# A change to a kernel

A Trainium2 kernel in Tile. Each change is traced through the code before it is run; then its result is given, and at the end why.

## The inputs

From the reference program:

~~~python
D_MODEL = 1024
BATCH = 1
SEQ = 256
DEPTH = 2
GRID_W = 64
CTX_LEN = 256
HEAD_DIM = 64
ATTN_WIDTH = D_MODEL // 2
N_HEADS = ATTN_WIDTH // HEAD_DIM
KV_HEADS = N_HEADS // 4
Q_PER_KV = N_HEADS // KV_HEADS
KV_WIDTH = KV_HEADS * HEAD_DIM
WINDOW = 128
ATTN_BLOCK = WINDOW
ATTN_SCALE = HEAD_DIM ** -0.5
ROPE_BASE = 10000.0
ROPE_PAIRS = HEAD_DIM // 4
SSM_WIDTH = D_MODEL // 4
SSM_GROUP = 16
SSM_GROUPS = SSM_WIDTH // SSM_GROUP
SSM_STATE = 64
LOG_DT_MIN = math.log(1e-3)
LOG_DT_MAX = math.log(1e-1)
CONV_WIDTH = D_MODEL // 4
CONV_K = 3
MIX_WIDTH = ATTN_WIDTH + SSM_WIDTH + CONV_WIDTH
Q_END = ATTN_WIDTH
K_END = Q_END + KV_WIDTH
V_END = K_END + KV_WIDTH
U_END = V_END + SSM_WIDTH
GB_END = U_END + CONV_WIDTH
GC_END = GB_END + CONV_WIDTH
IN_COLS = GC_END + CONV_WIDTH
SPLITS = (Q_END, K_END, V_END, U_END, GB_END, GC_END)
D_FF = ((8 * D_MODEL // 3 + 127) // 128) * 128
MACARON = 0.5
N_MOD = 9
EPS = 1e-6
NEG_INF = -1e30
~~~

The reference program's inputs, by name, type and shape:

~~~text
x: float32 [1, 256, 1024]
c: float32 [1, 1024]
ctx: float32 [1, 256, 1024]
c_ctx: float32 [1024]
w_ada: float32 [2, 1024, 9216]
b_ada: float32 [2, 9216]
norm_pre: float32 [2, 3, 1024]
norm_post: float32 [2, 3, 1024]
ffn_w_gate: float32 [2, 2, 1024, 2816]
ffn_w_up: float32 [2, 2, 1024, 2816]
ffn_w_down: float32 [2, 2, 2816, 1024]
w_in: float32 [2, 1024, 1792]
w_out: float32 [2, 1024, 1024]
attn_sink: float32 [2, 8]
ssm_lambda_re: float32 [2, 2, 16, 64]
ssm_lambda_im: float32 [2, 2, 16, 64]
ssm_log_step: float32 [2, 2, 16]
ssm_b_re: float32 [2, 2, 16, 64, 16]
ssm_b_im: float32 [2, 2, 16, 64, 16]
ssm_c_re: float32 [2, 2, 16, 16, 64]
ssm_c_im: float32 [2, 2, 16, 16, 64]
ssm_d: float32 [2, 256]
ssm_w_glu: float32 [2, 256, 256]
ssm_b_glu: float32 [2, 256]
conv_w: float32 [2, 3, 256]
~~~

## The kernel

This version passes the check below. Parts that the changes do not touch are left out, as marked.

~~~python
import math
from contextlib import ExitStack, contextmanager
import concourse.bass as bass
import concourse.tile as tile
from concourse import mybir
from concourse._compat import with_exitstack
F32 = mybir.dt.float32
F32R = mybir.dt.float32r
BF16 = mybir.dt.bfloat16
I32 = mybir.dt.int32
AF = mybir.ActivationFunctionType
OP = mybir.AluOpType
AX = mybir.AxisListType
PSUM = bass.MemoryType.PSUM
ENG = mybir.EngineType
NOSYNC = mybir.DependencyInfo(mybir.DependencyClass.NoSync, mybir.DependencyReason.DATA)
DRAM = bass.MemoryType.DRAM
D = 1024
KD = 8
NF = 22
NL = 2
SEQ = 256
CTX = 256
T = 512
EPS = 1e-6
SCALE = 64 ** -0.5
CH = 8
FGROUPS = (tuple(range(0, 5)), tuple(range(5, 10)), tuple(range(10, 15)), tuple(range(15, 22)))
RF = -27.0 / 1024
MAGIC_ROUND = 12582912.0
RAW = 4
WB = 6
FIRST = 3
SKEW_IN = 4
SLOTS = 39
ORDERED = (ENG.DVE, ENG.Activation, ENG.Pool, ENG.SP)
PO = (0, 1)
PI = (0, 1)
IP = ((), ())
KPAIRS = ((4, 5), (0, 1), (2, 6), (7, 3))
LP = (0, 1)
LT = 4
QSPLIT = (True, False)
PROG = (
    "q1 t10 u t10 U v t8 s0 t12 t8 t9 q0 q3 t11 k t12 s1 S2 w2 t9 t13 t11 t13 o0 S0 S5 T2 b0 q2 o1 V2 T5 w1 S1 b1 "
    "T0 w0 V5 S8 V0 T1 S11 e000 e050 e040 S3 T8 e210 e250 e100 e150 e140 V1 e110 e010 V8 w3 g S4 T11 e220 e120 e260 "
    "e060 e020 e340 e320 e160 e360 e270 e070 e170 w4 T3 V11 w5 T4 e370 e350 e300 e200 e130 e030 y10 e400 e240 y00 "
    "e330 S6 e310 e440 e470 e430 e410 e420 e450 V3 y30 e460 S7 e230 e550 y20 e500 T6 w7 e570 w6 e510 y40 e630 e660 "
    "e750 e540 e520 S10 e720 e740 e650 T7 e560 e760 e770 e700 S9 V6 e640 e730 e620 V4 e741 e610 e600 e771 e711 T9 "
    "e710 e670 e530 e611 y50 e751 V7 T10 e721 e361 y60 e621 e541 e701 y70 e651 e761 x0 z W1 V10 V9 e551 e601 e671 z "
    "e571 e631 e521 e731 e511 e561 e461 e661 e371 e641 e421 e201 y61 e241 W0 e341 e411 e531 e441 e301 e221 e431 "
    "e401 e451 e311 e471 e501 e331 z e131 e321 e121 e351 e251 e271 y71 e231 e261 e001 e211 y41 y51 z e161 e011 e151 "
    "e101 y31 e171 y21 e111 e141 y11 e021 e051 e071 e031 e041 e061 y01 x1",
    "t10 t8 S0 u t10 U S1 s0 r r t9 r r t8 r t12 v t12 t9 T0 S3 s1 S2 t11 T1 t11 V0 t13 t13 r r S4 r o0 S5 T2 S6 V1 "
    "o1 b0 r T4 V2 T3 V4 r b1 T5 S7 V5 r V3 T6 e001 e105 r e104 e011 e004 e100 r T7 e005 e002 e014 e101 e000 e012 g "
    "V7 r V6 e016 e006 e013 e017 e007 e015 e003 e107 e010 x0 e115 e102 e103 e114 e106 e112 e111 e117 e116 e113 e110 "
    "x1",
)
QP = ()
LPF = 4
TORD = (ENG.Activation, ENG.DVE)
UD = ((1, 0),)
UP = (1, 3, 5, 7)
KORD = (0, 4, 1, 5, 2, 6, 3, 7)
DTA = (5.1, 7.0, 6.64)
YB = (2.2, 2.9, 12.6)
YP = (45.0, 8.0, 4.12, 5.43, 8.37, 8.88, 12.75)
YS = ((6.42, 1.34, 4.28, 18.82, 6.31, 3.09, 0.29, 3.43, 7.65), (6.0, 2.0, 4.0, 16.0, 16.0, 4.0, 2.0, 4.0, 8.0))
YA = (1.0, 5.0, 0.1)
ND = 3
NDL = 2
FD = 1
class Trunk:
    def __init__(self, ctx, tc, a, out):
        self.tc, self.nc, self.a, self.out = tc, tc.nc, a, out
        self.n = 0
        self.streams = []
        self.pause = False
        P = lambda name, bufs, **k: ctx.enter_context(tc.tile_pool(name=name, bufs=bufs, **k))
        self.const = P("const", 1)
        self.slots = P("slots", SLOTS)
        self.small = P("small", 2)
        self.wpool = P("w", WB)
        self.mm = P("mm", 6, space=PSUM)
        self.ms = P("ms", 2, space=PSUM)
        self.dram = P("dram", 1, space=DRAM)
    def nm(self, s):
        self.n += 1
        return f"{s}_{self.n}"
    def slot(self, s="s", dt=F32, shape=(128, 512)):
        return self.slots.tile(list(shape), dt, name=self.nm(s), tag="s")
    def ps(self, s="p"):
        return self.mm.tile([128, 512], F32, name=self.nm(s), tag="mm")
    def pm(self, s="m"):
        return self.ms.tile([128, 512], F32, name=self.nm(s), tag="ms")
    def cst(self, name, shape, dt=F32):
        return self.const.tile(list(shape), dt, name=name)
    def tiny(self, s, w, dt=F32):
        return self.small.tile([128, w], dt, name=self.nm(s), tag=f"t_{s}_{w}_{dt}")
    def carve(self, s, w, dt=F32):
        if not self.scratch:
            t = self.slot("scr")
            self.scratch = [t[:, i * w:(i + 1) * w] for i in range(512 // w)]
        t = self.scratch.pop()
        return t if dt == F32 else t.bitcast(dt)
    def wraw(self, src, cols=1024):
        w = self.wpool.tile([128, 1024], F32, name=self.nm("wr"), tag="wr", bufs=RAW)
        self.nc.sync.dma_start(w[:, :cols], src)
        return w
    def wsplit(self, src, cols=1024, pool=False):
        nc = self.nc
        w = self.wraw(src, cols)
        h = self.wpool.tile([128, 1024], F32R, name=self.nm("wh"), tag="wh")
        nc.scalar.activation(h[:, :cols], w[:, :cols], AF.Copy)
        lo = self.wpool.tile([128, 1024], F32R, name=self.nm("wl"), tag="wl")
        eng = nc.gpsimd if pool else nc.vector
        eng.tensor_tensor(lo[:, :cols], w[:, :cols], h.bitcast(F32)[:, :cols], op=OP.subtract)
        return h, lo
    def split(self, x, lo, hi, pool=False):
        nc = self.nc
        xh = self.slot("xh", F32R)
        nc.scalar.activation(xh[:, lo:hi], x[:, lo:hi], AF.Copy)
        xl = self.slot("xl", F32R)
        (nc.gpsimd if pool else nc.vector).tensor_tensor(xl[:, lo:hi], x[:, lo:hi], xh.bitcast(F32)[:, lo:hi], op=OP.subtract)
        return xh, xl
    def mm3(self, p, w, acts, lo, hi, ks=None, start=True, stop=True, o=None):
        nc = self.nc
        o = lo if o is None else o
        po = p[:, o:o + hi - lo]
        wh, wl = w
        last = len(acts) - 1
        for i, (xh, xl) in enumerate(acts):
            k = ks[i] if ks else i
            c = slice(k * 128, k * 128 + 128)
            mm = lambda a_, x_, st, sp: nc.tensor.matmul(po, a_[:, c], x_[:, lo:hi], start=st, stop=sp,
                                                         skip_group_check=True)
            mm(wh, xh, start and i == 0, False)
            mm(wh, xl, False, False)
            mm(wl, xh, False, stop and i == last)
            self.tick(3 * (hi - lo) / 2370)
    def side(self, *gens, low=False):
        q = [list(gens), 0.0, 0.0, low]
        self.streams.append(q)
        return q
    def advance(self, q):
        while q[0]:
            try:
                q[2] = next(q[0][0])
                q[1] = 0.0
                return
            except StopIteration:
                q[0].pop(0)
        if q in self.streams:
            self.streams.remove(q)
    def tick(self, dt):
        for q in list(self.streams):
            if self.pause and q[3]:
                continue
            q[1] += dt
            if q[1] >= q[2]:
                self.advance(q)
    def drain(self, q):
        while q[0]:
            self.advance(q)
# ... lines 165 to 212 left out
    def conditioning(self):
        for s in range(2):
            self.nc.sync.dma_start(self.sb[:, s], self.a["cvec"][s:s + 1, :].to_broadcast([128, D]))
            self.nc.scalar.activation(self.sb[:, s], self.sb[:, s], AF.Silu)
    def ada_dot(self, w, l, m, b, s):
        self.nc.vector.scalar_tensor_tensor(self.junk, w, 1.0, self.sb[:, s], op0=OP.mult, op1=OP.mult,
                                            accum_out=self.mod[l][:, m, b, s:s + 1])
    def ada_end(self, l, m, bs, src=None):
# ... lines 221 to 223 left out
        mod = self.mod[l][:, m, bs]
        col = lambda x: x[:, bs, None].to_broadcast([128, n, 2])
        o = self.gs[l][s_][:, bs] if m % 3 == 1 else mod
        mod = mod if src is None else src
# ... lines 228 to 238 left out
    def ada(self, l, m, dt):
        first = 1 if l == NL - 1 and m >= 5 else 0
        if first:
            self.nc.gpsimd.memset(self.mod[l][:, m], 0.0)
        for b in range(KD):
            w = self.wraw(self.a["w_ada"][l, m, b])
            for s in range(first, 2):
                self.ada_dot(w, l, m, b, s)
            yield dt
        self.ada_end(l, m, slice(0, KD))
        yield 0.1
    def rstd_bcast(self, parts, lo, hi):
        nc = self.nc
        nb = (hi - lo) // 128
        p = parts if not isinstance(parts, tuple) else self.colsum(None, parts[0], lo, hi, True, False)
        if isinstance(parts, tuple):
            self.colsum(p, parts[1], lo, hi, False, True)
        v = self.tiny("v", 4)[:, :nb]
        nc.vector.tensor_scalar(v, p[:, :nb], 1.0 / (D * RF), EPS, op0=OP.mult, op1=OP.add)
# ... lines 258 to 294 left out
        return rb, (p[:, :256], p[:, 256:], rb[:, 256:])
    def colsum(self, p, t, lo, hi, first, last):
        p = p or self.pm("ss")
        for b in range((hi - lo) // 128):
            self.nc.tensor.matmul(p[:, b:b + 1], t[:, lo + b * 128:lo + (b + 1) * 128], self.rf[:, 0:1],
                                  start=first and b == 0, stop=last, skip_group_check=True)
        return p
    def square_acc(self, acc, src, n, lo, hi, last, sq):
        nc = self.nc
        if n == 0:
            nc.scalar.activation(acc[:, lo:hi], src[:, lo:hi], AF.Square)
        elif n == KD - 1:
            nc.scalar.activation(last[:, lo:hi], src[:, lo:hi], AF.Square)
        else:
            nc.scalar.activation(sq, src[:, lo:hi], AF.Square)
            nc.vector.tensor_tensor(acc[:, lo:hi], acc[:, lo:hi], sq, op=OP.add)
# ... lines 311 to 327 left out
    def newH(self):
        return [(self.slot("hh", F32R), self.slot("hl", F32R)) for _ in range(KD)]
# ... lines 330 to 361 left out
    def rows(self):
        nc = self.nc
        l = NL - 1
        for i in range(2):
            p = self.pm("pr")
            nc.tensor.matmul(p[:KD, :128], self.pv[l][i + 1][:, :, 1], self.ident, start=True, stop=True)
            t = self.slots.tile([128, 512], F32, name=self.nm("bt"), tag="bt", bufs=2)[:KD, :128]
            nc.scalar.activation(t, p[:KD, :128], AF.Copy)
            dr = self.dram.tile([KD, 128], F32, name=self.nm("pvr"))
# ... lines 371 to 390 left out
    def tail(self, t, y, i, U=None):
# ... lines 392 to 430 left out
    def mmr(self, p, act, w, t, o, start, stop):
        c = slice(CTX + t * 128, CTX + t * 128 + 128)
        (xh, xl), (wh, wl) = act, w
        mm = lambda x_, a_, st, sp: self.nc.tensor.matmul(p, x_[:, c], a_[:, o:o + 512], start=st, stop=sp,
                                                          skip_group_check=True)
        mm(xh, wh, start, False)
        mm(xl, wh, False, False)
        mm(xh, wl, False, stop)
    def ffn_last(self, U, pend):
        nc, a = self.nc, self.a
# ... lines 441 to 443 left out
        def glu(f, p):
            G[f] = self.slot("xh", F32R), self.slot("xl", F32R)
            gh, gl = G[f]
            g = self.slot("g")[:, lo:]
            u = p[:, 256:]
            nc.scalar.activation(g, p[:, :256], AF.Silu)
            nc.vector.tensor_tensor(u, g, u, op=OP.mult)
            nc.scalar.activation(gh[:, lo:], u, AF.Copy)
            nc.vector.tensor_tensor(gl[:, lo:], u, gh.bitcast(F32)[:, lo:], op=OP.subtract)
        def weights(f):
            return [self.wsplit(a["wgu"][l, 1, i, f], pool=i in LP or f < LPF) for i in range(2)]
        def down(f, t, h):
            if not y:
                y.extend([self.ps("yr") for _ in range(2)] for _ in range(2))
            if f not in wd:
                wd[f] = self.wsplit(a["wdr"][f], pool=2 in LP)
            self.mmr(y[t][h], G[f], wd[f], t, h * 512, f == 0, f == NF - 1)
        W = []
        for f in range(2):
            for i, tag in enumerate(("wh", "wl")):
                w = self.wpool.tile([128, 1024], F32, name=self.nm("wf"), tag=tag)
# ... lines 465 to 480 left out
        H = self.newH()
# ... lines 482 to 503 left out
    def skewed(self, units, H, pend, done):
        W = {}
        for i, (span, q) in enumerate(pend):
            self.drain(q)
            lo, hi, s = span
            use = [n for n, u in enumerate(units) if s in u[1]]
            have = list(W)[-(WB // 2):] if i else []
            use = [n for n in have[::-1] if n in use] + [n for n in use if n not in have]
            first = use[:2]
            for n in first:
                if n not in have:
                    W[n] = units[n][0]()
            ps = [self.ps("sk") for _ in first]
            for k in range(KD):
# ... lines 518 to 522 left out
            for n in use[2:]:
                if n not in have:
                    W[n] = units[n][0]()
                p = self.ps("sk")
                for h, w in enumerate(W[n]):
                    self.mm3(p, w, H, lo, hi, None, h == 0, True, h * 256)
                done(n, p, span)
    def ffn(self, l, j, H, pend, nxt, order=None):
# ... lines 531 to 534 left out
        for gi, fs in enumerate(FGROUPS):
            G = {}
            def glu(f, pg, pu, lo, hi, late=False):
                if f not in G:
                    G[f] = self.slot("xh", F32R), self.slot("xl", F32R)
                gh, gl = G[f]
                g = (self.own("tbb1") if late else self.slot("g"))[:, lo:hi]
                nc.scalar.activation(g, pg, AF.Silu)
                nc.vector.tensor_tensor(pu, g, pu, op=OP.mult)
                nc.scalar.activation(gh[:, lo:hi], pu, AF.Copy)
                nc.vector.tensor_tensor(gl[:, lo:hi], pu, gh.bitcast(F32)[:, lo:hi], op=OP.subtract)
            def weights(f, pool=True):
                return [self.wsplit(a["wgu"][l, j, i, f], pool=pool and i in PI) for i in range(2)]
            def gate_up(f, ws, lo, hi, late=False):
                ps = [self.ps("pgu") for _ in range(2)]
                for p, w in zip(ps, ws):
                    self.mm3(p, w, H, lo, hi)
                glu(f, ps[0][:, lo:hi], ps[1][:, lo:hi], lo, hi, late)
            rest = fs
            if gi == 0 and not isinstance(pend, list):
                rest = fs[FIRST:]
                new = lambda s: self.wpool.tile([128, 1024], F32R, name=self.nm(s), tag=s)
# ... lines 557 to 567 left out
            elif gi == 0:
                rest = fs[SKEW_IN:]
                units = [(lambda f=f: weights(f), (0, 1)) for f in fs[:SKEW_IN]]
                self.skewed(units, H, pend, lambda n, p, span: glu(fs[n], p[:, :256], p[:, 256:], *span[:2]))
            if gi == 0:
                self.pause = False
            for f in rest:
                ws = weights(f, gi == 0 and f != fs[FIRST] * FD)
# ... lines 576 to 582 left out
            def evac(d, lo, hi, c=0):
                if gi == 0:
                    nc.scalar.activation(y[d][:, lo:hi], pd[d][:, lo:hi], AF.Copy)
                else:
                    nc.vector.tensor_tensor(y[d][:, lo:hi], y[d][:, lo:hi], pd[d][:, lo:hi], op=OP.add)
                if lastg:
                    self.square_acc(yacc, y[d], c, lo, hi, ysq, pd[d][:, lo:hi])
            def down(d):
                return self.wsplit(a["wd"][2 * l + j, d, :, fs[0] * 128:(fs[-1] + 1) * 128], n * 128,
                                   pool=lastg and d % 2 in PO)
            def downs(ds, lo, hi):
                for ks in (range(n - 1), range(n - 1, n)):
                    for d in ds:
                        if not ks.start:
                            if d not in wd:
                                wd[d] = down(d)
                            pd[d] = self.ps("pd")
                        self.mm3(pd[d], wd[d], acts[ks.start:ks.stop], lo, hi, ks, ks.start == 0, ks.stop == n)
            if not lastg:
                downs(range(ND), 0, T)
# ... lines 603 to 607 left out
            H2 = self.newH()
            yacc, ysq = (self.own("tvv", 2) for _ in range(2))
            for q in [q for q in self.streams if q[3]]:
                self.drain(q)
# ... lines 612 to 629 left out
    def own(self, tag, bufs=1):
        return self.slots.tile([128, 512], F32, name=self.nm(tag), tag=tag, bufs=bufs)
# ... lines 632 to 654 left out
    def ssm_params(self):
# ... lines 656 to 679 left out
        pw = self.wpool.tile([128, 1024], F32, name=self.nm("pw"), tag="wr", bufs=RAW)[:, :2 * 9 * w]
# ... lines 681 to 722 left out
        self.pw = [self.dram.tile([128, 512], F32, name=self.nm("pw")) for _ in range(2)]
# ... lines 724 to 728 left out
        for _ in range(2):
            v.tensor_tensor(self.m8, self.m8, self.m8, op=OP.mult)
        u8 = self.un
        for _ in range(3):
# ... lines 733 to 742 left out
        def like(x):
            if len(x.shape) == 3:
                return x.rearrange("p (a b) -> p a b", a=orr.shape[1])
            return x
# ... lines 747 to 753 left out
    def ssm_tables(self, l):
        nc, a, g = self.nc, self.a, self.nc.gpsimd
        dr = lambda s, n=1024: self.dram.tile([128, n], F32, name=self.nm(s))
        tb = self.own
        for gh in range(2):
            self.M[l, gh] = dr("M")
# ... lines 760 to 803 left out
        zd = self.dram.tile([256, 240], F32, name=self.nm("Z"))
        for gq in range(4):
            gs = slice(4 * gq, 4 * gq + 4)
            ws = slice(4 * gq, 4 * gq + 4)
            VV = []
# ... lines 809 to 893 left out
    def ssm_chunks1(self, u):
        nc = self.nc
        ut = []
        for half in range(2):
            t = self.wpool.tile([128, 1024], F32, name=self.nm("ut"), tag="wr", bufs=RAW)
# ... lines 899 to 911 left out
    def ssm_chunks2(self, ut):
        nc = self.nc
        U = []
# ... lines 915 to 927 left out
    def ssm_states(self, l, gh, U):
        nc = self.nc
        v = nc.vector
        E, pe = [], []
        for ri in range(2):
            w = self.wraw(self.W[l, gh, ri])
            p = self.ps("pe")
            for i in range(8):
                for d in range(2):
                    hf = slice(64 * d, 64 * d + 64)
                    nc.tensor.matmul(p[hf, i * 64:(i + 1) * 64], w[:, i * 128 + 64 * d:i * 128 + 64 * d + 64],
                                     U[8 * gh + i][:, 64 * d:64 * d + 64], start=True, stop=True,
                                     skip_group_check=True, tile_position=(0, 64 * d))
            e = self.own("tx", 2)
            nc.scalar.activation(e, p, AF.Copy)
            E.append(e)
            pe.append(p)
        R = []
        for i in range(3):
            r = self.own("tvv", 2) if i < 2 else self.own("tt")
            nc.sync.dma_start(r, self.R[l, gh, i])
            R.append(r)
        co, si, rho = R
        tt = [self.own("tw"), self.own("tz")]
        X = [self.own("tc"), self.own("tpw")]
        for i in range(2):
            nc.gpsimd.tensor_tensor(tt[i], E[1 - i], si, op=OP.mult)
        for i, o in enumerate((OP.add, OP.subtract)):
            v.tensor_tensor(pe[i], pe[i], co, op=OP.mult)
            v.tensor_tensor(X[i], pe[i], tt[i], op=o)
        Y = [self.own(f"tbb{i}") for i in range(2)]
        for i in range(2):
            v.tensor_tensor_scan(Y[i], rho, X[i], 0.0, op0=OP.mult, op1=OP.add)
        S = [self.slot("S") for _ in range(2)]
        z = lambda x: x.rearrange("p (g c) -> p g c", c=64)
        f, r = slice(0, 64), slice(64, 128)
        for i, o, tags in ((1, OP.add, ("tw", "tz")), (0, OP.subtract, ("tc", "tpw"))):
            tt = [self.own(t) for t in tags]
            nc.gpsimd.tensor_tensor(tt[1], Y[1 - i], si, op=OP.mult)
            v.tensor_tensor(tt[0], Y[i], co, op=OP.mult)
            s, t0, t1 = z(S[i]), z(tt[0]), z(tt[1])
            v.memset(s[f, :, 0:1], 0.0)
            v.memset(s[r, :, 31:32], 0.0)
            v.tensor_tensor(s[f, :, 1:64], t0[f, :, 0:63], t1[f, :, 0:63], op=o)
            v.tensor_tensor(s[r, :, 30::-1], t0[r, :, 0:31], t1[r, :, 0:31], op=o)
            v.tensor_tensor(s[r, :, 63:31:-1], t0[r, :, 31:63], t1[r, :, 31:63], op=o)
        return S
    def ssm_out(self, l, gh, U, S, lo):
        nc = self.nc
        cl = lo // CH
        n = 64 - cl
        m = self.wraw(self.M[l, gh])
        vt = [self.wraw(self.V[l, gh, ri]) for ri in range(2)]
        yt = self.wpool.tile([128, 1024], F32, name=self.nm("yt"), tag="wr", bufs=RAW)
        ng, r = 128 // n, 8 * n // 128
        p = self.ps("py")
        for k in range(r):
            for i in range(3):
                for q in range(ng):
                    g = q * r + k
                    u = S[i - 1][:, g * 64 + cl:g * 64 + 64] if i else U[8 * gh + g][:, cl:64]
                    nc.tensor.matmul(p[n * q:n * q + n, k * 128:k * 128 + 128], u,
                                     (vt[i - 1] if i else m)[:, g * 128:g * 128 + 128], start=i == 0, stop=i == 2,
                                     skip_group_check=True, tile_position=(0, n * q))
        o = yt[:, :128 * r].rearrange("p (j g h) -> p g j h", j=CH, g=r)
        pv = p[:, :128 * r].rearrange("p (g j h) -> p g j h", g=r, j=CH)
        nc.scalar.activation(o[:, :r // 2], pv[:, :r // 2], AF.Copy)
        nc.vector.tensor_copy(o[:, r // 2:], pv[:, r // 2:])
        return yt
    def ssm_back(self, yt, lo):
        nc = self.nc
        cl = lo // CH
        n = 64 - cl
        p = self.ps("pyt")
        pv = p.rearrange("p (c j) -> p c j", j=CH)
        for j in range(CH):
            for q in range(128 // n):
                c = slice(n * q, n * q + n)
                nc.tensor.matmul(pv[c, cl:, j], yt[c, j * n:j * n + n], self.ident[c, c], start=True, stop=True,
                                 skip_group_check=True, tile_position=(n * q, n * q))
        g = self.slot("gelu")[:, lo:]
        x = p[:, lo:]
        nc.scalar.activation(g, x, AF.Square, scale=math.sqrt(0.044715))
        nc.vector.scalar_tensor_tensor(g, g, 1.0, x, op0=OP.add, op1=OP.mult)
        nc.scalar.activation(g, g, AF.Tanh, scale=math.sqrt(2.0 / math.pi))
        nc.vector.scalar_tensor_tensor(g, g, 1.0, x, op0=OP.add, op1=OP.mult)
        return g
    def ssm_glu(self, l, G, cat, lo):
        nc = self.nc
        wg = self.slot("wglu")
        nc.sync.dma_start(wg, self.a["w_glu"][l])
        for half in range(2):
            p = self.ps("pglu")
            for k in range(2):
                nc.tensor.matmul(p[:, lo:], wg[:, k * 256 + half * 128:k * 256 + half * 128 + 128], G[k],
                                 start=k == 0, stop=k == 1)
            o = p[:, lo:]
            nc.scalar.activation(o, o, AF.Tanh, bias=self.misc[:, l, 16 + half:17 + half], scale=0.25)
            nc.vector.scalar_tensor_tensor(o, o, 1.0, G[half], op0=OP.add, op1=OP.mult)
            ch, cl = self.slot("xh", F32R), self.slot("xl", F32R)
            nc.scalar.activation(ch[:, lo:], o, AF.Copy, scale=0.25)
            nc.vector.scalar_tensor_tensor(cl[:, lo:], o, 0.25, ch.bitcast(F32)[:, lo:], op0=OP.mult, op1=OP.subtract)
            cat[6 + half] = ch, cl
    def attn_s(self, l, i, q, k, qt):
        nc = self.nc
        S = [self.ps("S") for _ in range(2)]
        for part in ((qt,) if qt is not None else (0, 1)):
            for ab in range(2):
                pr = slice(64 * ab, 64 * ab + 64)
                if qt is not None:
                    o, qo = S[ab], CTX + qt * 128
                else:
                    o, qo = S[ab][:, part * 256:part * 256 + 256], part * 128
                xy = ((0, 0), (1, 0), (0, 1)) if len(q) > 1 else ((0, 0),)
                for n, (x, y) in enumerate(xy):
                    nc.tensor.matmul(o, q[x][pr, qo:qo + 128], k[y][pr, :o.shape[1]], start=n == 0,
                                     stop=qt is None and n == len(xy) - 1, skip_group_check=True, tile_position=(64 * ab, 0))
        if qt is not None:
            c = 384 if qt == 0 else 256
            for ab in range(2):
                nc.tensor.matmul(S[ab][:, c:c + 128], self.identb, self.trib[:, qt], start=False, stop=True,
                                 skip_group_check=True)
        n = 1 if qt is not None else 2
        w = 512 // n
        mx = self.tiny("mx", 4)
        for ab in range(2):
            nc.vector.tensor_reduce(mx[:, n * ab:n * ab + n], S[ab].rearrange("p (n k) -> p n k", n=n), axis=AX.X,
                                    op=OP.max)
        sink = self.misc[:, l, 4 * i:4 * i + 2 * n] if n == 2 else self.misc[:, l, 4 * i:4 + 4 * i:2]
        cols = [slice(j, j + 1) for j in range(2 * n)]
        nm, es, sm = (self.tiny(t, 4) for t in ("nm", "es", "sm"))
        for c in cols:
            nc.vector.tensor_scalar(nm[:, c], mx[:, c], -SCALE, sink[:, c], op0=OP.mult, op1=OP.min)
        for c in cols:
            nc.vector.tensor_scalar(es[:, c], nm[:, c], sink[:, c], None, op0=OP.subtract)
        Pm = [self.slot("P") for _ in range(2)]
        part = lambda j: Pm[j // n][:, j % n * w:j % n * w + w]
        for j in range(2 * n):
            nc.scalar.activation(part(j), S[j // n][:, j % n * w:j % n * w + w], AF.Exp, bias=nm[:, j:j + 1],
                                 scale=SCALE, accum_out=sm[:, j:j + 1])
        nc.scalar.activation(es[:, :2 * n], es[:, :2 * n], AF.Exp)
        for c in cols:
            nc.vector.tensor_scalar(sm[:, c], sm[:, c], es[:, c], None, op0=OP.add)
        rd = self.tiny("rd", 4)[:, :2 * n]
        nc.vector.reciprocal(rd, sm[:, :2 * n])
        for j in range(2 * n):
            nc.scalar.activation(part(j), part(j), AF.Copy, scale=rd[:, j:j + 1])
        return Pm
    def attn_t(self, Pm, qt):
        nc = self.nc
        PT = []
        for ab in range(2):
            pt = self.pm("pt")
            for j in range(4):
                o = j if qt is not None else 2 * (j % 2) + j // 2
                nc.tensor.transpose(pt[:, o * 128:(o + 1) * 128], Pm[ab][:, j * 128:(j + 1) * 128], self.ident)
            t = self.slot("PT")
            if ab:
                nc.vector.tensor_copy(t, pt)
            else:
                nc.scalar.activation(t, pt, AF.Copy)
            PT.append(t)
        return PT
    def attn_pv(self, PT, vt, cat, i, qt):
        nc = self.nc
        O = self.ps("O")
        nk, w = (4, 128) if qt is not None else (2, 256)
        for kt in range(nk):
            for ab in range(2):
                pr = slice(64 * ab, 64 * ab + 64)
                nc.tensor.matmul(O[pr, :w], vt[:, kt * 128 + 64 * ab:kt * 128 + 64 * ab + 64],
                                 PT[ab][:, kt * w:(kt + 1) * w], start=kt == 0, stop=kt == nk - 1,
                                 skip_group_check=True, tile_position=(0, 64 * ab))
        ch, cl = cat[i]
        o = 0 if qt is None else CTX + qt * 128
        nc.scalar.activation(ch[:, o:o + w], O[:, :w], AF.Copy)
        nc.vector.tensor_tensor(cl[:, o:o + w], O[:, :w], ch.bitcast(F32)[:, o:o + w], op=OP.subtract)
    def mixer(self, l, H, pend, newH):
        nc, a = self.nc, self.a
        last = l == NL - 1
        both = self.spans
        lo = CTX if last else 0
        ev, cat = {}, {}
        def evac(t, p, lo, hi=T):
            if t not in ev:
                ev[t] = self.slot("wi")
            nc.scalar.activation(ev[t][:, lo:hi], p, AF.Copy)
        def rope(t):
            s = ev[t]
            sw = self.slot("sw")
            mask = [(i + 16) % 32 for i in range(32)]
            nc.vector.stream_shuffle(sw[:, 256:], s[:, 256:], mask)
            nc.gpsimd.tensor_tensor(sw[:, 256:], sw[:, 256:], self.ropec[:, 1], op=OP.mult)
            nc.gpsimd.tensor_tensor(s[:, 256:], s[:, 256:], self.ropec[:, 0], op=OP.mult)
            nc.gpsimd.tensor_tensor(s[:, 256:], s[:, 256:], sw[:, 256:], op=OP.add)
        pi = {}
        def tile_in(t):
            if t not in pi:
                pi[t] = self.ps("pw"), self.wsplit(a["w_in"][l, t], pool=t in IP[last])
                self.mm3(pi[t][0], pi[t][1], H[:4], lo, T, range(4), True, False)
                return
            p, w = pi.pop(t)
            self.mm3(p, w, H[4:], lo, T, range(4, 8), False, True)
            evac(t, p[:, lo:], lo)
            if t >= 12:
                conv(t - 12)
        def conv(h):
            z = ev[12 + h]
            cw = self.misc[:, l, 18 + 3 * h:21 + 3 * h]
            nc.gpsimd.tensor_tensor(z[:, lo:], z[:, lo:], ev[10 + h][:, lo:], op=OP.mult)
            o = self.slot("cv")
            nc.gpsimd.tensor_scalar(o[:, lo:], z[:, lo:], cw[:, 1:2], None, op0=OP.mult)
            for slo, shi, _ in (both[1:] if last else both):
                nc.vector.scalar_tensor_tensor(o[:, slo + 1:shi], z[:, slo:shi - 1], cw[:, 0:1], o[:, slo + 1:shi],
                                               op0=OP.mult, op1=OP.add)
                nc.vector.scalar_tensor_tensor(o[:, slo:shi - 1], z[:, slo + 1:shi], cw[:, 2:3], o[:, slo:shi - 1],
                                               op0=OP.mult, op1=OP.add)
            nc.gpsimd.tensor_tensor(o[:, lo:], o[:, lo:], ev[8 + h][:, lo:], op=OP.mult)
            cat[4 + h] = self.split(o, lo, T)
        units = [(lambda t=t: [self.wsplit(a["w_in"][l, t + i], pool=i in PI) for i in range(2)],
                  (1,) if last and t >= 4 else (0, 1)) for t in range(0, 8, 2)]
        def done(n, p, span):
            for h in range(2):
                t = 2 * n + h
                evac(t, p[:, h * 256:h * 256 + 256], span[0], span[1])
                if span[2] == 1 and (t == 2 or t >= 4):
                    rope(t)
        self.skewed(units, H, pend, done)
        u = [ev[0], ev[1]]
        U, ut, vt = [], [], self.slot("vt")
        def vtok():
            pv = self.pm("pvt")
            for tt in range(4):
                nc.tensor.transpose(pv[:, tt * 128:(tt + 1) * 128], ev[3][:, tt * 128:(tt + 1) * 128], self.ident)
            nc.scalar.activation(vt, pv, AF.Copy)
        S, yt, G = [], [], []
        for i in range(4):
            cat[i] = (self.slot("ch", F32R), self.slot("cl", F32R))
        if not last:
            y = [self.slot("y") for _ in range(KD)]
            yacc, ysq = self.slot("yacc"), self.slot("ysq")
        wo, po, ny, H2, out = {}, {}, ([], []), [], []
        def weight(d):
            wo[d] = self.wsplit(a["w_out"][l, d], pool=True)
        def part(d, k, s):
            lo, hi, _ = both[s]
            p, done = po.setdefault((d, s), ([], []))
            if not p:
                p.append(self.ps("po"))
            self.mm3(p[0], wo[d], [cat[k]], lo, hi, [k], not done, len(done) == KD - 1)
            done.append(k)
        def oevac(d, s):
            lo, hi, _ = both[s]
            p = po.pop((d, s))[0][0][:, lo:hi]
            nc.scalar.activation(y[d][:, lo:hi], p, AF.Copy)
            self.square_acc(yacc, y[d], len(ny[s]), lo, hi, ysq, p)
            ny[s].append(d)
        def bound(s):
            if not out:
                H2.extend(newH())
            g = self.boundary(y, (yacc, ysq), l, 1, both[s], (H2, l, 2))
            out.append((both[s], self.side(g) if s else [[g], 0.0, 0.0, False]))
            self.advance(out[s][1])
        qs, ks = {}, []
        def qsplit(i):
            qs[i] = self.split(ev[4 + i], lo, T, pool=i in QP)
        def ksplit():
            ks.extend(self.split(ev[2], 0, T))
        wr, yr, us, q = {}, {}, [], []
        def rows_out(t, h, k):
            i = [k in z for z in KPAIRS].index(True)
            if (h, i) not in wr:
                wr[h, i] = self.wsplit(a["w_outr"][h, i], pool=True)
            p, done = yr.setdefault((t, h), ([], []))
            if not p:
                p.append(self.ps("yr"))
            self.mmr(p[0], cat[k], wr[h, i], t, KPAIRS[i].index(k) * 512, not done, len(done) == KD - 1)
            done.append(k)
        def halves():
            return [us[d // 2][:, d % 2 * 256:d % 2 * 256 + 256] for d in range(KD)]
        def tail(t):
            if not us:
                us.extend(self.slot("u") for _ in range(KD // 2))
            q.append(self.tail(t, [yr[t, h][0][0] for h in range(2)], 0, halves()))
            for _ in range(2 - t):
                next(q[t])
        rows = self.rows() if last else None
        units = [(i, qt) for i in range(4) for qt in ((0, 1) if last else (0, 1, None))]
        P, PT = {}, {}
        def attn_s(n):
            i, qt = units[n]
            if not QSPLIT[last]:
                qs[i] = ev[4 + i],
            P[n] = self.attn_s(l, i, qs[i], ks if QSPLIT[last] else (ev[2],), qt)
        def early_out(n):
            if last:
                rows_out(n // 100, n // 10 % 10, n % 10)
            else:
                part(n // 100, n // 10 % 10, n % 10)
        steps = dict(
            t=tile_in, u=lambda n: ut.extend(self.ssm_chunks1(u)), U=lambda n: U.extend(self.ssm_chunks2(ut)),
            v=lambda n: vtok(), k=lambda n: ksplit(), q=qsplit,
            s=lambda n: S.append(self.ssm_states(l, n, U)), o=lambda n: yt.append(self.ssm_out(l, n, U, S[n], lo)),
            b=lambda n: G.append(self.ssm_back(yt[n], lo)), w=weight, r=lambda n: next(rows, None),
            g=lambda n: self.ssm_glu(l, G, cat, lo), e=early_out, x=tail if last else bound, S=attn_s,
            y=lambda n: oevac(n // 10, n % 10), z=lambda n: self.advance(out[0][1]), W=weight,
            T=lambda n: PT.update({n: self.attn_t(P.pop(n), units[n][1])}),
            V=lambda n: self.attn_pv(PT.pop(n), vt, cat, *units[n]))
        for step in PROG[last].split():
            steps[step[0]](int(step[1:] or 0))
        return (halves(), q) if last else (H2, out)
    @contextmanager
    def in_order(self, *engines):
        ins = self.nc.cur_bb.bb.instructions
        last = ins[-1]
        yield
        prev = {}
        for i in ins[next(k for k in reversed(range(len(ins))) if ins[k] is last) + 1:]:
            if i.engine in engines:
                if i.engine in prev:
                    self.tc.add_manual_dep(i, prev[i.engine], NOSYNC, reason="in_order")
                prev[i.engine] = i.name
    def first(self, H, ws):
        nc, a = self.nc, self.a
        g0, sh = self.gs[0][0], self.mod[0]
        cs = self.slot("cvp")
        nc.gpsimd.memset(cs[:, :256], 0.0)
        cv = cs[:, :256].rearrange("p (k s) -> p k s", k=KD)
        sel = cs[:, 256:258]
        nc.scalar.activation(self.cv, self.cv, AF.Silu)
        nc.vector.tensor_copy(cv[:, :, :2], self.cv)
        rows, xn = {}, {}
        def row(d, *ms):
            if d not in rows:
                rows[d] = self.ps("ad") if d < 2 else self.pm("ad")
            for m in ms or range(2):
                w = self.wraw(a["w_ada0"][d, m])
                for k in range(KD):
                    g = slice(k % 4 * 32, k % 4 * 32 + 32)
                    nc.tensor.matmul(rows[d][g, m * 128:m * 128 + 128], cv[:, k], w[:, k * 128:k * 128 + 128],
                                     start=k < 4, stop=k >= 4, skip_group_check=True, tile_position=(0, k % 4 * 32))
        acc = self.slot("xacc")
        for d in range(KD):
            sq = self.slot("xq") if d else acc
            nc.scalar.activation(sq, self.x[d], AF.Square)
            if d:
                nc.vector.tensor_tensor(acc, acc, sq, op=OP.add)
        row(0, 0)
        p = self.colsum(None, acc, 0, T, True, True)
        nc.vector.tensor_reduce(sel, self.ident.rearrange("p (i s) -> p s i", i=4)[:, :2], axis=AX.X, op=OP.add)
        nc.vector.tensor_copy(self.identb, self.ident)
        def copy(d):
            t = self.own("tx", 2)[:, :256]
            nc.scalar.activation(t, rows[d][:, :256], AF.Copy)
            rows[d] = rows[d], t
        def weights(lo, hi):
            for (h, l_), src in ws:
                w = self.slot("wr0")[:, :hi - lo]
                nc.sync.dma_start(w, src[:, lo:hi])
                nc.scalar.activation(h[:, lo:hi], w, AF.Copy)
                nc.gpsimd.tensor_tensor(l_[:, lo:hi], w, h.bitcast(F32)[:, lo:hi], op=OP.subtract)
        def norm(d):
            xn[d] = self.own(("tw", "tz", "tc")[d % 3])
            for lo, hi in ((0, CTX), (CTX, T)) if d == 0 else ((0, T),):
                nc.vector.tensor_tensor(xn[d][:, lo:hi], self.x[d][:, lo:hi], rb[:, lo:hi], op=OP.mult)
        def sums(d):
            p, t = rows.pop(d)
            o = p[:, None, 256:260]
            for m in range(2):
                nc.tensor.matmul(o[:, 0, 2 * m:2 * m + 2], t[:, m * 128:m * 128 + 128], sel, start=True, stop=True,
                                 skip_group_check=True)
            for m in (1, 0):
                self.ada_end(0, m, slice(d, d + 1), o[:, :, 2 * m:2 * m + 2])
        def out(d):
            xh, xl = H[d]
            h = self.slot("h32")
            for lo, hi, s in self.spans:
                g, b = g0[:, d, s:s + 1], sh[:, 0, d, s:s + 1]
                nc.scalar.activation(xh[:, lo:hi], xn[d][:, lo:hi], AF.Identity, bias=b, scale=g)
                nc.vector.tensor_scalar(h[:, lo:hi], xn[d][:, lo:hi], g, b, op0=OP.mult, op1=OP.add)
            nc.vector.tensor_tensor(xl, h, xh.bitcast(F32), op=OP.subtract)
        gen = self.rstd_bcast(p, 0, T)
        next(gen)
        row(0, 1)
        weights(0, 256)
        copy(0)
        bs = self.bada[:, :, 1::3]
        nc.vector.tensor_scalar(bs, bs, 1.0, None, op0=OP.add)
        sums(0)
        try:
            next(gen)
        except StopIteration as e:
            rb = e.value[0]
        norm(0)
        out(0)
        norm(1)
        row(1)
        copy(1)
        def between(d, n):
            if n == 1 and d < KD - 1:
                sums(d + 1)
                out(d + 1)
                if d < KD - 2:
                    norm(d + 2)
            if n == 4 and d < KD - 2:
                row(d + 2)
                copy(d + 2)
# ... lines 1335 to 1338 left out
        for d in range(KD):
            yield lambda n: between(d, n)
        self.conditioning()
    def run(self):
        self.setup()
        H = self.newH()
        pend = self.first
        self.pause = True
        for l in range(NL):
            last = l == NL - 1
            if l == 0:
                bg = [self.side(*[self.ada(0, m, DTA[0]) for m in (2, 3, 4, 5, 6, 7)], low=True),
                      self.side(self.ssm_params(), self.ssm_tables(0), low=True)]
            else:
                bg = [self.side(*[self.ada(1, m, DTA[2]) for m in (3, 4, 5, 6, 7, 8)], low=True)]
            H2, pend = self.ffn(l, 0, H, pend, (l, 1), self.spans[::-1] if last else None)
            for q in bg:
                self.drain(q)
            H3, pend = self.mixer(l, H2, pend, self.newH)
            if last:
                self.ffn_last(H3, pend)
            else:
# ... lines 1361 to 1366 left out
def trunk_kernel(ctx: ExitStack, tc: tile.TileContext, a, out):
    ctx.enter_context(tc.manual_schedule(engines={mybir.EngineType.PE}))
    Trunk(ctx, tc, a, out).run()
def _pack(i):
    import numpy as np
    f = lambda x: np.ascontiguousarray(np.asarray(x))
    i = {k: np.asarray(v) for k, v in i.items()}
    o = {}
# ... lines 1375 to 1393 left out
    at = w[:, :512].reshape(NL, 2, 4, 64, D).transpose(0, 2, 1, 3, 4).reshape(NL, 512, D)
# ... lines 1395 to 1399 left out
    sk = np.broadcast_to(sk[None, :, :, :, None], (128, NL, 4, 2, 2)).reshape(128, NL, 16)
    pp = lambda x: x.reshape(NL, 2, 128).transpose(2, 0, 1)
    cw = i["conv_w"].reshape(NL, 3, 2, 128).transpose(3, 0, 2, 1).reshape(128, NL, 6)
    o["misc"] = f(np.concatenate([sk, pp(i["ssm_b_glu"]), cw], axis=2))
    lay = lambda x: x.transpose(1, 3, 0, 2).reshape(128, NL * 16)
    ls = np.broadcast_to(i["ssm_log_step"][..., None], (NL, 2, 16, 64))
    o["ssm_par"] = f(np.stack([lay(i["ssm_lambda_re"]), lay(i["ssm_lambda_im"]), lay(ls)], axis=1))
# ... lines 1407 to 1414 left out
    o["k_mask16"] = f(np.tile(np.eye(32, 16, dtype=np.float32), (4, 1)))
# ... lines 1416 to 1431 left out
def build(arrays):
    import concourse.bacc as _bacc
    nc = _bacc.Bacc("TRN2", target_bir_lowering=False, num_devices=1)
    a = {k: nc.dram_tensor(f"in_{k}_dram", v.shape, mybir.dt.from_np(v.dtype), kind="ExternalInput").ap()
         for k, v in arrays.items()}
    out = nc.dram_tensor("out_0_dram", (2, 128, D), F32, kind="ExternalOutput").ap()
    with tile.TileContext(nc, schedule_with_timeline_sim=True) as tc:
        trunk_kernel(tc, a, out)
    return nc
def kernel(**inputs):
    import numpy as _np
    from concourse.bass_utils import run_bass_kernel_spmd as _run
    arrays = _pack(inputs)
    nc = build(arrays)
    r = _run(nc, [{f"in_{k}_dram": v for k, v in arrays.items()}], core_ids=[0])
    got = r.results[0]["out_0_dram"]
    return _np.ascontiguousarray(_np.asarray(got).reshape(1, SEQ, D))
~~~

## The check

Each version is built for the chip and then run in the instruction-level simulator with its race detector on. The run must end, and the outputs must be finite and agree with the reference within bounds. A version can fail by a data race, a semaphore race, a deadlock, NaN or inf, wrong values, a read of memory that it has not written, or a refusal by the build. The simulator fills memory that was never written with NaN and refuses most reads of bytes that still belong to an earlier tile. Tile gives a tile its slot at its first write; tiles of one tag take their slots in the order in which the code first writes them, while other ready work may be reordered; a deadlock over slots is found when the kernel is built.

## Change 1, to the kernel above

~~~diff
--- before.py
+++ after.py
@@ -42,8 +42,8 @@
 LT = 4
 QSPLIT = (True, False)
 PROG = (
-    "q1 t10 u t10 U v t8 s0 t12 t8 t9 q0 q3 t11 k t12 s1 S2 w2 t9 t13 t11 t13 o0 S0 S5 T2 b0 q2 o1 V2 T5 w1 S1 b1 "
-    "T0 w0 V5 S8 V0 T1 S11 e000 e050 e040 S3 T8 e210 e250 e100 e150 e140 V1 e110 e010 V8 w3 g S4 T11 e220 e120 e260 "
+    "q0 t10 k u t10 U q1 S2 v t8 s0 t12 T2 S5 t8 t9 V2 q3 t12 T5 S0 s1 t9 w2 t11 V5 T0 t13 t11 V0 t13 o0 q2 S1 b0 "
+    "o1 w1 S8 b1 w0 T1 S11 e000 e050 e040 S3 T8 e210 e250 e100 e150 e140 V1 e110 e010 V8 w3 g S4 T11 e220 e120 e260 "
     "e060 e020 e340 e320 e160 e360 e270 e070 e170 w4 T3 V11 w5 T4 e370 e350 e300 e200 e130 e030 y10 e400 e240 y00 "
     "e330 S6 e310 e440 e470 e430 e410 e420 e450 V3 y30 e460 S7 e230 e550 y20 e500 T6 w7 e570 w6 e510 y40 e630 e660 "
     "e750 e540 e520 S10 e720 e740 e650 T7 e560 e760 e770 e700 S9 V6 e640 e730 e620 V4 e741 e610 e600 e771 e711 T9 "
@@ -56,6 +56,7 @@
     "V7 r V6 e016 e006 e013 e017 e007 e015 e003 e107 e010 x0 e115 e102 e103 e114 e106 e112 e111 e117 e116 e113 e110 "
     "x1",
 )
+EARLY = ((2, 5, 0), ())
 QP = ()
 LPF = 4
 TORD = (ENG.Activation, ENG.DVE)
@@ -1028,7 +1029,7 @@
             nc.scalar.activation(ch[:, lo:], o, AF.Copy, scale=0.25)
             nc.vector.scalar_tensor_tensor(cl[:, lo:], o, 0.25, ch.bitcast(F32)[:, lo:], op0=OP.mult, op1=OP.subtract)
             cat[6 + half] = ch, cl
-    def attn_s(self, l, i, q, k, qt):
+    def attn_s(self, l, i, q, k, qt, early=False):
         nc = self.nc
         S = [self.ps("S") for _ in range(2)]
         for part in ((qt,) if qt is not None else (0, 1)):
@@ -1060,7 +1061,7 @@
             nc.vector.tensor_scalar(nm[:, c], mx[:, c], -SCALE, sink[:, c], op0=OP.mult, op1=OP.min)
         for c in cols:
             nc.vector.tensor_scalar(es[:, c], nm[:, c], sink[:, c], None, op0=OP.subtract)
-        Pm = [self.slot("P") for _ in range(2)]
+        Pm = [self.own("bt", 2) if early else self.slot("P") for _ in range(2)]
         part = lambda j: Pm[j // n][:, j % n * w:j % n * w + w]
         for j in range(2 * n):
             nc.scalar.activation(part(j), S[j // n][:, j % n * w:j % n * w + w], AF.Exp, bias=nm[:, j:j + 1],
@@ -1073,7 +1074,7 @@
         for j in range(2 * n):
             nc.scalar.activation(part(j), part(j), AF.Copy, scale=rd[:, j:j + 1])
         return Pm
-    def attn_t(self, Pm, qt):
+    def attn_t(self, Pm, qt, early=False):
         nc = self.nc
         PT = []
         for ab in range(2):
@@ -1081,7 +1082,7 @@
             for j in range(4):
                 o = j if qt is not None else 2 * (j % 2) + j // 2
                 nc.tensor.transpose(pt[:, o * 128:(o + 1) * 128], Pm[ab][:, j * 128:(j + 1) * 128], self.ident)
-            t = self.slot("PT")
+            t = self.own("tws", 2) if early else self.slot("PT")
             if ab:
                 nc.vector.tensor_copy(t, pt)
             else:
@@ -1218,7 +1219,8 @@
             i, qt = units[n]
             if not QSPLIT[last]:
                 qs[i] = ev[4 + i],
-            P[n] = self.attn_s(l, i, qs[i], ks if QSPLIT[last] else (ev[2],), qt)
+            P[n] = self.attn_s(l, i, qs[i], ks if QSPLIT[last] else (ev[2],), qt,
+                               n in EARLY[last])
         def early_out(n):
             if last:
                 rows_out(n // 100, n // 10 % 10, n % 10)
@@ -1231,7 +1233,7 @@
             b=lambda n: G.append(self.ssm_back(yt[n], lo)), w=weight, r=lambda n: next(rows, None),
             g=lambda n: self.ssm_glu(l, G, cat, lo), e=early_out, x=tail if last else bound, S=attn_s,
             y=lambda n: oevac(n // 10, n % 10), z=lambda n: self.advance(out[0][1]), W=weight,
-            T=lambda n: PT.update({n: self.attn_t(P.pop(n), units[n][1])}),
+            T=lambda n: PT.update({n: self.attn_t(P.pop(n), units[n][1], n in EARLY[last])}),
             V=lambda n: self.attn_pv(PT.pop(n), vt, cat, *units[n]))
         for step in PROG[last].split():
             steps[step[0]](int(step[1:] or 0))
~~~

### Trace

1. The diff, hunk by hunk.
- `PROG[0]`: only the opening of the layer-0 mixer order changes. Attention units 2, 5 and 0 move forward among the `t`, `s` and `q` steps; everything from `T1 S11 e000` on stays.
- `EARLY = ((2, 5, 0), ())`: unit numbers, used by layer 0 only.
- `attn_s(..., early=False)`: `Pm` comes from tag `bt` (2 buffers, [128,512] F32) instead of tag `s`.
- `attn_t(..., early=False)`: `PT` comes from tag `tws` (2 buffers) instead of tag `s`.
- Inner `attn_s` and the `T` lambda pass `n in EARLY[last]`.

2. Is any step lost or doubled? The new opening holds q0 q1 q2 q3, k, u, U, v, s0 s1, o0 o1, b0 b1, w0 w1 w2, t8 to t13 twice each, S2 S5 S0 S1 S8 S11, T2 T5 T0 T1 and V2 V5 V0. The old opening holds the same set. The multisets agree.

3. Does each early step find its data? Layer 0 has units (i, qt) with qt in (0, 1, None), so n=2 is (0, None), 5 is (1, None), 0 is (0, 0), 1 is (0, 1), 8 is (2, None) and 11 is (3, None).
- q0, q1 and k read `ev[4]`, `ev[5]` and `ev[2]`. `self.skewed(...)` evacuates t=0..7 and ropes t=2 and t>=4 before the loop over PROG.
- S2 needs `qs[0]` and `ks`: q0 and k precede it. S5 needs `qs[1]`: q1 precedes. S8 needs q2, which precedes. S11 needs q3, which precedes.
- V2 reads `vt`. `v` precedes it and reads `ev[3]`, ready from skewed.
Every dictionary key exists at its use.

4. Do the convolutions still find their inputs? The second t12 calls `conv(0)`, which reads `ev[12]`, `ev[10]` and `ev[8]`; the second t10 and second t8 come before it. The second t13 calls `conv(1)`, reading `ev[11]` and `ev[9]`; the order is `t9 w2 t11 V5 T0 t13 t11 V0 t13`, where that t9 and the later t11 are second halves. Closed.

5. Append-based lists: `S` is filled s0 then s1, `yt` o0 then o1, `G` b0 then b1. o0 follows s0, b0 follows o0, o1 follows s1, b1 follows o1. Indices stay right. U precedes s0.

6. Can two `bt` buffers deadlock? PE is in manual order, so a `Pm` pair must be freed by an earlier PE step than the one that transposes the next pair.
- S2 takes both. T2 transposes them: `Pm[ab][:, j * 128:...]`, last read.
- S5 needs both; T2 stands just before it.
- S0 needs both; T5 stands just before it.
- T0 is the last reader. S1 and S8 use tag `s`, as neither is in EARLY.
No pair waits on a later PE instruction.

7. And `tws`? T2 fills both and V2 reads them. T5 needs both, and V2 precedes T5. T0 needs both, and V5 precedes T0. V0 is the last reader. The sequence closes as for `bt`.

8. Could another live tile hold these tags? `rows()` uses `bt` with `bufs=2`, but exists only if `last`. `ssm_states` uses tx, tvv, tt, tw, tz, tc, tpw and tbb, none of these. `ssm_tables` is partly left out; `run` drains `bg`, which holds `ssm_tables(0)`, before calling `mixer`. `ssm_chunks1` and `ssm_chunks2` are partly left out and are not guessed at. Tag `tws` appears in no printed line of the old kernel; if it were new it would add 2 x 2048 = 4096 bytes per partition. The total cannot be formed because setup is left out.

9. PSUM tag `mm`, 6 banks. Held across steps are only half-finished `pw` tiles: t10; then t8; t8 and t12 over s0 (two `pe`) and S5 (two `S`), giving 4; t12 and t9 over V2 (one `O`); t9 over S0 and s1; t11 over V5; t11 and t13. `S` is freed by Exp and `pe` by vector work, needing no later PE step. Never more than 4 must coexist. Tag `ms` has 2: `v` takes one and frees it by a copy. T2 takes two, freed by copies into `tws`. T5's copies wait for V2, already earlier on PE.

10. Weight buffers. `wh`/`wl` have 6: two t weights are open at most, then w2 with t11 and t13, later w1 and w0 once those close. That is at most 3 needed. `wr` has 4: between u and U stands the second t10, which loads no weight; the s steps release theirs through PE reads.

11. Tag `s`, 39 slots, is the tightest. H holds 16 and ev[0..7] hold 8. Taking U as two slots (an assumption, since ssm_chunks2 is cut), the part besides H runs: q0 9, k 10, u 8, t10 9, U 11, q1 12, v 12, s0 14, t8 15, V2 17 (first write of `cat[0]`), q3 18, t12 peaks at 19 and ends at 18, s1 20, t9 21, V5 23 (`cat[1]`). With H this is 39. The old order reached 37 by its t9, with two P slots among them.

12. If that estimate is short by a slot, does V5 block for ever? Its evacuation into `cl` would wait. PE still goes on: T0's transposes write `pt` and depend on S0's `Pm`; the first half of t13 uses `pw` and a weight pair, with O, pw11 and pw13 making only three `mm` banks. That half is the last reader of `H[:4]` and frees eight `s` slots. Its weight split uses `wr`, `wh` and `wl`, not `s`, and other ready work may be reordered around the blocked copy. T0's copies into `tws` wait for V5's matmuls, not its evacuation. V0's PE work stands after t13. No cycle. After t13's first half the count is about 24+8, and conv's peak stays below 39.

13. Operand and value checks. `own` gives [128,512] F32, the same shape and type as `slot`. Exp and Copy write all four 256-column parts before transposition; for S0, n=1 and the width is 512. PT is written whole by either copy. V2 writes columns 0 to 255 of `cat[0]` and V0 columns 256 to 383, as before. In the unchanged tail, e000 reads `cat[0]` in columns 0 to 255, written by V2; e050 and e040 follow both convs; e210 follows V5, and w0, w1, w2 precede their uses.

14. Race between neighbours? Row tiles of `attn_s` write `S[0]` and `S[1]`, separate banks, which fits the rule in the Trainium skill's PSUM page against different row tiles in one bank. The transposes moved near `ssm_states` use other tiles. Tile orders slot reuse by release.

15. Weighing. No fault was found. The riskiest new access is T5's copy into `tws` over T2's `PT`; it is closed by the order `V2 q3 t12 T5`, as `T5 S0` closes `bt`. What remains is the unseen use and size of `tws`, and the near-full tag `s`. The forecast is a pass.

Verdict before the run: it passes the check (chance of passing: 83 in 100).

### Result

The version passed the check. It also gave the right result on a Trainium2 chip.

## Why change 1 passed

A near version deadlocked:

~~~text
DeadlockException: Deadlock detected!
Tile P_930_5320 (needed by I-5322, InstActivation from kernel.py::1066) is waiting for a slot of tag 's' of pool 'slots' (bufs=39); all of that tag's slots are held by P_929_5319, S_863_5035, S_864_5036, S_917_5279, S_918_5280, U_825_4876, U_827_4883, U_829_4890, U_831_4897, ch_791_4786, cl_792_4787, hh_624_3517, hh_626_3519, hh_628_3521, hh_630_3523, hh_632_3525, hh_634_3527, hh_636_3529, hh_638_3531, hl_625_3518, hl_627_3520, hl_629_3522, hl_631_3524, hl_633_3526, hl_635_3528, hl_637_3530, hl_639_3532, vt_790_4785, wi_773_4540, xh_809_4804, xh_815_4827, xh_832_4899, xh_892_5173, xh_896_5199, [cut]
[cut]
~~~

From that version to this one (the hunks that bear on the fault; 4 others are left out):

~~~diff
--- before.py
+++ after.py
@@ -43,6 +43,6 @@
 QSPLIT = (True, False)
 PROG = (
-    "q0 t10 k u t10 U q1 S2 v t8 s0 t12 T2 S5 t8 t9 V2 q3 t12 T5 s1 S0 w2 t11 V5 t9 q2 T0 t13 S8 t11 V0 o0 t13 S1 "
-    "b0 o1 w1 b1 w0 T1 S11 e000 e050 e040 S3 T8 e210 e250 e100 e150 e140 V1 e110 e010 V8 w3 g S4 T11 e220 e120 e260 "
+    "q0 t10 k u t10 U q1 S2 v t8 s0 t12 T2 S5 t8 t9 V2 q3 t12 T5 S0 s1 t9 w2 t11 V5 T0 t13 t11 V0 t13 o0 q2 S1 b0 "
+    "o1 w1 S8 b1 w0 T1 S11 e000 e050 e040 S3 T8 e210 e250 e100 e150 e140 V1 e110 e010 V8 w3 g S4 T11 e220 e120 e260 "
     "e060 e020 e340 e320 e160 e360 e270 e070 e170 w4 T3 V11 w5 T4 e370 e350 e300 e200 e130 e030 y10 e400 e240 y00 "
     "e330 S6 e310 e440 e470 e430 e410 e420 e450 V3 y30 e460 S7 e230 e550 y20 e500 T6 w7 e570 w6 e510 y40 e630 e660 "
@@ -57,4 +57,5 @@
     "x1",
 )
+EARLY = ((2, 5, 0), ())
 QP = ()
 LPF = 4
@@ -1061,5 +1062,5 @@
         for c in cols:
             nc.vector.tensor_scalar(es[:, c], nm[:, c], sink[:, c], None, op0=OP.subtract)
-        Pm = [self.slot("P") for _ in range(2)]
+        Pm = [self.own("bt", 2) if early else self.slot("P") for _ in range(2)]
         part = lambda j: Pm[j // n][:, j % n * w:j % n * w + w]
         for j in range(2 * n):
@@ -1082,5 +1083,5 @@
                 o = j if qt is not None else 2 * (j % 2) + j // 2
                 nc.tensor.transpose(pt[:, o * 128:(o + 1) * 128], Pm[ab][:, j * 128:(j + 1) * 128], self.ident)
-            t = self.slot("PT")
+            t = self.own("tws", 2) if early else self.slot("PT")
             if ab:
                 nc.vector.tensor_copy(t, pt)
~~~

The narrow place is tag `s` (39 slots) between `s1` and the first half of `t13`. Until `H[:4]` gets its last read there, all 16 `hh`/`hl` slots stay held.

In the near version the waiting tile is `P_930`. Counting `nm` calls on from `S_918`, it is likely the second `Pm` of `S0`. Besides `P_929` the holders come to 38: 16 H, four `U`, four `S`, `ch`/`cl`, `vt`, one `wi`, and five splits (five printed `xh`, with five `xl` likely in the cut part). So `P_930` is one slot short. `T0` needs it, and PE runs in code order with `t13` behind `T0`, so H cannot shrink.

In this version `self.own("bt", 2) if early` and `self.own("tws", 2) if early` take those tiles out of `s`. `T2 S5`, `T5 S0` and `V2 q3 t12 T5` recycle the two pairs. The count reaches 38 at `s1`, and 39 with the `wi` of `t9`. The `ch` and `cl` of `V5` would make 41, so that evacuation likely waits. PE does not: `T0` uses `bt` and `tws`, `t13` follows, and eight H slots return.

The deciding rule, slots held until the last reader with PE in program order, comes from the code and the message.

The trace in hindsight. The forecast was right. Step 12 decides it, with 6 and 7: a blocked `V5` evacuation stops no PE work.

Step 11 is false in "Taking U as two slots": the message prints four `U` tiles from the unchanged `ssm_chunks2`. So "With H this is 39" should be 41, and "reached 37" for the old order should be 39. Step 12's "about 24+8" should be 25+8 = 33. The case that step 12 kept as an "if" is therefore likely the real one.

Step 9 is false in "t8 and t12 over s0": only `t8` is open there, giving 3 banks with two `pe`; 4 is right at `S5`.

Steps 8 and 11 rested on left-out lines. The pass settles that `bt` and `tws` fit and do not deadlock.

To carry over. When work is moved earlier in a fixed PE order, count the tag's held slots up to the next PE step that frees some, and check that no PE step before that one needs a tile still waiting for a slot. An evacuation that only a later PE step can unblock is harmless only if no PE step before that one depends on it.
